# A change to a kernel

A Trainium2 kernel in raw Bass. Each change is traced through the code before it is run; then its result is given, and at the end why.

## The inputs

From the reference program:

~~~python
D_MODEL = 1024
BATCH = 1
SEQ = 256
DEPTH = 4
DEC_BATCH = 1
DEC_SEQ = 64
PAST_LEN = 128
CHUNK = 64
N_MIXERS = 3
N_A = (DEPTH + 2) // 3
N_B = (DEPTH + 1) // 3
N_C = DEPTH // 3
NORM_EPS = 1e-6
ROPE_THETA = 500000.0
Q_BLOCK = 128
A_HEADS = 16
A_HEAD_DIM = 64
A_KV_HEADS = 2
A_ROT = A_HEAD_DIM // 4
IDX_HEADS = 8
IDX_DIM = 64
IDX_ROT = IDX_DIM // 4
TOPK_MAX = 256
A_O_Q = A_HEADS * A_HEAD_DIM
A_O_K = A_O_Q + A_KV_HEADS * A_HEAD_DIM
A_O_V = A_O_K + A_KV_HEADS * A_HEAD_DIM
A_O_QI = A_O_V + IDX_HEADS * IDX_DIM
A_O_KI = A_O_QI + IDX_DIM
A_IN = A_O_KI + IDX_HEADS
B_HEAD_DIM = 64
B_HEADS = D_MODEL // B_HEAD_DIM
B_DECAY_LORA = 64
B_ICL_LORA = 64
B_GATE_LORA = 128
B_GN_EPS = 64e-5
C_HEADS = 16
C_NOPE = 64
C_ROPE = 32
C_V = 64
C_Q_RANK = 512
C_KV_RANK = 256
C_IN = C_Q_RANK + C_KV_RANK + C_ROPE
D_FF = 2816
CONV_W = 3
kernel_name = 'hybrid_dsa_rwkv7_mla_convffn_step'
F32 = jnp.float32
~~~

The reference program's inputs, by name, type and shape:

~~~text
x_prompt: float32 [1, 256, 1024]
x_sample: float32 [1, 64, 1024]
cache_a_k: float32 [2, 1, 128, 2, 64]
cache_a_v: float32 [2, 1, 128, 2, 64]
cache_a_idx: float32 [2, 1, 128, 64]
state_b_wkv: float32 [1, 1, 16, 64, 64]
state_b_shift: float32 [1, 1, 1024]
cache_c_latent: float32 [1, 1, 128, 256]
cache_c_rope: float32 [1, 1, 128, 32]
state_ffn_conv: float32 [4, 1, 2, 5632]
n_mix: float32 [4, 1024]
n_ffn: float32 [4, 1024]
n_final: float32 [1024]
a_w_in: float32 [2, 1024, 1864]
a_w_out: float32 [2, 1024, 1024]
b_mu: float32 [1, 6, 1024]
b_w_rkv: float32 [1, 3, 1024, 1024]
b_w0: float32 [1, 1024]
b_w1: float32 [1, 1024, 64]
b_w2: float32 [1, 64, 1024]
b_a0: float32 [1, 1024]
b_a1: float32 [1, 1024, 64]
b_a2: float32 [1, 64, 1024]
b_g1: float32 [1, 1024, 128]
b_g2: float32 [1, 128, 1024]
b_k_k: float32 [1, 1024]
b_k_a: float32 [1, 1024]
b_r_k: float32 [1, 16, 64]
b_ln_w: float32 [1, 1024]
b_ln_b: float32 [1, 1024]
b_w_out: float32 [1, 1024, 1024]
c_w_in: float32 [1, 1024, 800]
c_g_q: float32 [1, 512]
c_g_kv: float32 [1, 256]
c_w_uq: float32 [1, 512, 1536]
c_w_ukv: float32 [1, 256, 2048]
c_w_out: float32 [1, 1024, 1024]
f_w_up: float32 [4, 1024, 5632]
f_w_conv: float32 [4, 3, 5632]
f_b_conv: float32 [4, 5632]
f_w_down: float32 [4, 2816, 1024]
~~~

## The kernel

This version passes the check below. Parts that the changes do not touch are left out, as marked.

~~~python
from contextlib import ExitStack
import numpy as np
import concourse.bass as bass
from concourse import mybir
F32 = mybir.dt.float32
F32R = mybir.dt.float32r
ALU = mybir.AluOpType
ACT = mybir.ActivationFunctionType
D, KD = 1024, 8
SEQ, DEC, PAST = 256, 64, 128
T = DEC + SEQ
KEYS = PAST + T
# ... lines 13 to 16 left out
PAIRS = 8
# ... lines 18 to 41 left out
def constants():
# ... lines 43 to 51 left out
    def tables(rot):
        half = rot // 2
        inv = np.float32(500000.0) ** (-np.arange(half, dtype=np.float32) / np.float32(half))
        ang = (pos[:, None] * inv[None, :]).astype(np.float32)
        return np.cos(ang).T, np.sin(ang).T
    def rotate(rot, base, n, m):
        p = np.zeros((n, m), np.float32)
        half = rot // 2
# ... lines 60 to 107 left out
        self.kind, self.idx, self.kt, self.w, self.loads, self.chunks = kind, idx, kt, w, loads, chunks
# ... lines 109 to 114 left out
def build(nc, i_, o_):
# ... lines 116 to 118 left out
    def cols(w, c0, n, k0=0, kt=None):
        kt = kt or w.shape[0] // 128
# ... lines 121 to 125 left out
    for layer in range(DEPTH):
        mixer, inst = layer % 3, layer // 3
# ... lines 128 to 175 left out
    with ExitStack() as ctx:
# ... lines 177 to 188 left out
        def sem(name):
# ... lines 190 to 218 left out
        def C(name, rows=128):
# ... lines 220 to 242 left out
        PT = take("PT", [128, 1024])
# ... lines 244 to 250 left out
        KIT = take("KIT", [128, KEYS])
        QIT = take("QIT", [128, 4, T])
# ... lines 253 to 261 left out
        relu = take("relu", [128, 2, 576])
# ... lines 263 to 286 left out
        LATH, LATL = (t[:, 4 * T:4 * T + 2 * KEYS].rearrange("p (k n) -> p k n", k=2) for t in (XHf, XLf))
# ... lines 288 to 290 left out
        MX = take("MX", [128, KD, T])
        R = take("R", [128, KD, T])
        K = take("K", [128, KD, T])
        VV = take("VV", [128, KD, T])
        LW = take("LW", [128, KD, T])
        A = take("A", [128, KD, T])
# ... lines 297 to 312 left out
        SLOT_B, PART_B = 4 * SLOT, 2048
        early, late = raw_at + SLOT_B * OUT0, raw_at + SLOT_B * (1 - OUT0)
        MT, Md, Mo, P0 = (chunk_parts(nm, early + PART_B * z) for z, nm in enumerate(("MT", "Md", "Mo", "P0")))
        N1, N2, N3, IQT = (chunk_parts(nm, late + PART_B * z) for z, nm in enumerate(("N1", "N2", "N3", "IQT")))
        spots = [[raw_at + SLOT_B * (2 * part + (OUT0 if odd else 1 - OUT0)) + PART_B * z for part in (1, 2) for z in range(4)]
                 for odd in range(2)]
        NT, RBT, RKT, BTt, KTt, VTt = ([chunk_parts(f"{nm}{par}", spots[par][z]) for par in range(2)]
                                       for z, nm in enumerate(("NT", "RBT", "RKT", "BTt", "KTt", "VTt")))
        DT, HT = chunk_parts("DT", spots[0][6]), chunk_parts("HT", spots[0][7])
        SSi = chunk_parts("SSi", spots[1][6])
        RH, X1, U, Z0, Z1 = (chunk_parts(nm, over + PART_B * z) for z, nm in enumerate(("RH", "X1", "U", "Z0", "Z1")))
        Z = [Z0, Z1]
        lw_at = over + 6 * size([128, KD, T])
        state_s, state_p, YC, YS, YN = (chunk_parts(nm, lw_at + PART_B * z)
# ... lines 327 to 331 left out
        psum = [ctx.enter_context(nc.psum_tensor(f"bank{b}", [128, 512], F32)) for b in range(8)]
        w_raw = [sem("w_raw0"), sem("w_raw1")]
        (w_hi, w_lo, mm_done, con_in, vec_in, x_in, cache_in, stored) = map(
            sem, "w_hi w_lo mm_done con_in vec_in x_in cache_in stored".split())
        (vt_ready, v_copied, xt_ready, x_done, sq_done, ssq_done, ms_done, rms_done, xn_done) = map(
            sem, "vt_ready v_copied xt_ready x_done sq_done ssq_done ms_done rms_done xn_done".split())
        (u_evac, c2_done, hist_done, ust_done, ffn_step, silu_done, g_done, ust_turned, ust_copied) = map(
            sem, "u_evac c2_done hist_done ust_done ffn_step silu_done g_done ust_turned ust_copied".split())
        (tile_evac, perm_done, cos_done, rope_done, turned, turned_in, rows_out, dots_done, relu_done, score_done,
         mask_done, mask_copied) = map(sem, ("tile_evac perm_done cos_done rope_done turned turned_in rows_out dots_done "
                                             "relu_done score_done mask_done mask_copied").split())
        (qk_done, max_done, exp_done, prob_done, pt_turned, pt_act, pt_dve, pv_done, oh_done, ol_done) = map(
            sem, "qk_done max_done exp_done prob_done pt_turned pt_act pt_dve pv_done oh_done ol_done".split())
        rows_turned = sem("rows_turned")
        (dve_c, act_c, pool_c, pads_set, y_turned, y_copied, xh_done, rstd_done, u_raw, cosr_done, rows_scaled) = map(
            sem, "dve_c act_c pool_c pads_set y_turned y_copied xh_done rstd_done u_raw cosr_done rows_scaled".split())
# ... lines 348 to 353 left out
        norm_of, k_ = {}, 1
        for layer in range(DEPTH):
            norm_of[layer, "mix"] = k_ - 1
            if layer % 3 == 2:
                norm_of[layer, "cq"], norm_of[layer, "ckv"] = k_, k_ + 1
                k_ += 2
            norm_of[layer, "ffn"] = k_
            k_ += 2
        norm_final = k_ - 1
        x_norms = [j for j, (_, n) in enumerate(NORMS) if n == 8]
        xs_of = {j: s for s, j in enumerate(x_norms)}
# ... lines 365 to 377 left out
            GAIN[norm_of[layer, "ffn"]] = ("n_ffn", layer)
        GAIN[norm_final] = ("n_final", 0)
        TILES = ((0, 64), (64, 128), (192, 128))
        (mix_done, rkv_evac, lora_in, lora_mid, lora_act, lora_out, lora_evac, shift_set, shift_turned, shift_out) = map(
            sem, "mix_done rkv_evac lora_in lora_mid lora_act lora_out lora_evac shift_set shift_turned shift_out".split())
        (lw_done, cc_done, decay_done, lwp_done, prev_done, kk_raw, kk_sq, hs_done, hs_root, bonus_in, bonus_out, rec_ready) = map(
            sem, "lw_done cc_done decay_done lwp_done prev_done kk_raw kk_sq hs_done hs_root bonus_in bonus_out rec_ready".split())
        (state_in, rec_pe, rec_act, rec_dve, p0_done, iqt_done, y_sq, y_var, y_root, y_normed, y_parts) = map(
            sem, "state_in rec_pe rec_act rec_dve p0_done iqt_done y_sq y_var y_root y_normed y_parts".split())
        state_stored, gate_done = sem("state_stored"), sem("gate_done")
# ... lines 388 to 413 stand in the diff
        ACT_AT = {key: z + 1 for z, key in enumerate(key for key in PE_ORDER if key[0] not in ON_DVE)}
        def bank_of(name, c):
            return psum[(PE_AT[name, c] - 1) % 8]
        def bank(name, c):
            return bank_of(name, c)[:, :].rearrange("p (q n) -> p q n", q=PAIRS)
        def taken(eng, name, c):
            if name in ON_DVE:
                eng.wait_ge(rec_dve, DVE_AT[name, c])
            else:
                eng.wait_ge(rec_act, ACT_AT[name, c])
        def over_pairs(name):
# ... lines 425 to 430 stand in the diff
        @block.sync
        def _(sp):
            sp.dma_start(con[:, :], i_["const"]).then_inc(con_in, 16)
            xs, xp = i_["x_sample"][0], i_["x_prompt"][0]
# ... lines 435 to 437 left out
            def load(n, f=None, i=None):
                s = slabs[n]
                for dst, src in s.loads:
                    sp.dma_start(raw[n % 2][:, 0:s.kt * s.w].rearrange("p (k w) -> p k w", w=s.w)[:, :, dst:dst + src.shape[2]],
# ... lines 442 to 447 left out
            while n < N:
                s = slabs[n]
                if s.kind == "up":
                    layer = s.layer
                    w = i_["f_w_up"][layer]
# ... lines 453 to 460 left out
                else:
                    wait_free(n)
                    if s.kind == "out" and s.layer == 1 and s.idx == 0:
                        sp.wait_ge(rec_pe, PE_AT["q", CHUNKS - 1])
# ... lines 465 to 471 left out
        r_, e_, q_, w_ = 0, 0, 0, 0
# ... lines 473 to 485 left out
        def _(pool):
# ... lines 487 to 515 left out
            def rope_cos(q, t_count, table, rows=128):
# ... lines 517 to 520 left out
                pool.tensor_tensor(qcos[0:rows, q % 2, :], qraw[0:rows, q % 2, :], table, ALU.mult).then_inc(cos_done, 1)
# ... lines 522 to 553 left out
            def pool_rwkv(layer):
# ... lines 555 to 568 left out
                state = i_["state_b_wkv"][0, 0].rearrange("(q e) i j -> e i q j", e=2)
                for e in range(2):
                    pool.dma_start(SSi[64 * e:64 * e + 64, :, :], state[e]).then_inc(state_in, 16)
# ... lines 572 to 579 left out
                    return pool.tensor_tensor(dst[:, :, :], src[:, :, :], over_pairs("eye"), ALU.add)
# ... lines 581 to 585 left out
                plus_eye(P0, MT).then_inc(p0_done, 1)
                for c in range(CHUNKS):
                    taken(pool, "qT", c)
                    plus_eye(IQT, N2).then_inc(iqt_done, 1)
                    if c + 1 < CHUNKS:
                        taken(pool, "mT", c + 1)
                        plus_eye(P0, MT).then_inc(p0_done, 1)
# ... lines 593 to 598 left out
            def pool_mla(layer):
# ... lines 600 to 602 left out
                pool.dma_start(cl[:, :], i_["cache_c_latent"][0, 0]).then_inc(cache_in, 16)
                pool.dma_start(cr[:, 64:96], i_["cache_c_rope"][0, 0]).then_inc(cache_in, 16)
# ... lines 605 to 623 left out
            for layer in range(DEPTH):
                mixer, inst = layer % 3, layer // 3
                if mixer == 0:
                    if inst:
                        pool.wait_ge(x_done, 8 * xs_of[norm_of[layer, "mix"]] + 8)
                    for dup in range(2):
                        for g in range(2):
                            pool.dma_start(ck[:, g, dup, :], i_["cache_a_k"][inst, 0, :, g, :]).then_inc(cache_in, 16)
                        pool.dma_start(ci[:, dup, :], i_["cache_a_idx"][inst, 0]).then_inc(cache_in, 16)
                    pool.dma_start(Vc[:, :], i_["cache_a_v"][inst, 0].rearrange("p g d -> p (g d)")).then_inc(cache_in, 16)
# ... lines 634 to 649 left out
                    pool.wait_ge(mask_done, inst + 1)
# ... lines 651 to 671 left out
        def _(pe):
# ... lines 673 to 678 left out
            def product(out, n, c0, xh, xl, m=128, start=True, stop=True, before=None):
                wh, wl = parts(n)
                kt = slabs[n].kt
                for k in range(kt):
# ... lines 683 to 687 left out
                    last = pe.matmul(out, b, xh(k), start=False, stop=(stop and k == kt - 1))
                last.then_inc(mm_done, 1)
# ... lines 690 to 705 left out
            for k in range(KD):
                if k >= 2:
                    pe.wait_ge(x_done, k - 1)
                for z, (c, n_) in enumerate(TILES):
                    last = turn(psum[k % 2][:, c:c + n_], xin[0:n_, z, k * 128:(k + 1) * 128])
                last.then_inc(xt_ready, 1)
            def qk(q, qt, kt_of, kdim):
# ... lines 713 to 718 left out
                for e in range(2):
                    last = pe.matmul(psum[5][64 * e:64 * e + 64, 0:192], qt(e)[:, 0:64], kt_of(e)[:, 0:192], start=True, stop=True)
                last.then_inc(qk_done, 1)
# ... lines 722 to 734 left out
            def values(q, vals):
# ... lines 736 to 749 left out
                for e in range(2):
                    vs = vals(e)[1]
                    last = pe.matmul(outs[e][:, 0:64], vs, PT[0:64, 896 + 64 * e:960 + 64 * e], start=False, stop=True,
                                     skip_group_check=True)
                last.then_inc(pv_done, 1)
# ... lines 755 to 765 left out
            def ffn(layer):
# ... lines 767 to 784 left out
                def down(m, j, first):
                    for half in range(2):
                        pe.wait_ge(w_lo, m * 2 + (d0 + half + 1))
                        if half == 0 and not first:
                            pe.wait_ge(x_done, m + (xb - 1))
                        if first:
                            pe.wait_ge(g_done, F0 + 11 * (half + 1))
# ... lines 792 to 795 left out
                for z in range(2):
                    last = turn(psum[6][0:88, 128 * z:128 * z + 128], ust[:, z, :, :].rearrange("p r c -> p (r c)"))
                last.then_inc(ust_turned, 1)
# ... lines 799 to 804 left out
            def dsa(layer):
                inst, s0, jn = layer // 3, first_slab[layer, "mix"], norm_of[layer, "mix"]
# ... lines 807 to 835 left out
                pe.wait_ge(rows_scaled, inst + 1)
                for z, (c, n_) in enumerate(TILES):
                    b = psum[(6, 7, 4)[z]]
                    for g in range(2):
                        turn(b[0:n_, 64 * g:64 * g + 64], KT[0:64, g, PAST + c:PAST + c + n_])
                    turn(b[0:n_, 128:256], VTf[:, c:c + n_])
                    turn(b[0:n_, 256:320], KIT[0:64, PAST + c:PAST + c + n_])
                    turn(b[0:n_, 320:448], WIf[:, c:c + n_]).then_inc(rows_turned, 1)
# ... lines 844 to 858 stand in the diff
                def pair_qk(p):
                    pe.wait_ge(rope_done, Rb + 8 + p)
                    if p == 0:
                        pe.wait_ge(relu_done, 8 * inst + 8)
# ... lines 863 to 865 left out
                for p in range(PAIRS):
# ... lines 867 to 873 left out
                    g = slice(64 * (p // 4), 64 * (p // 4) + 64)
                    values(Q + p, lambda e: (Vc[:, g], Vt[0:64, 0, g], Vt[:, 1, g], Vt[:, 2, g]))
                mixer_out(layer, lambda k: OH[:, k, :], lambda k: OL[:, k, :], lambda: pe.wait_ge(ol_done, Q + PAIRS))
            def pe_rwkv(layer):
# ... lines 878 to 889 left out
                for a in range(3):
                    r_ = (slice(0, 64), slice(64, 128), slice(0, 128))[a]
                    c_ = (slice(0, 64), slice(64, 128), slice(128, 256))[a]
                    pe.wait_ge(mix_done, 4 + a)
                    for k in range(KD):
                        last = pe.matmul(psum[4 + a][r_, 0:T], L1[:, k, c_], MX[:, k, :], start=(k == 0), stop=(k == KD - 1))
                    last.then_inc(lora_mid, 1)
                    pe.wait_ge(lora_act, a + 1)
                    for m in range(KD):
# ... lines 899 to 901 left out
                        pe.matmul(psum[i % 4][:, 0:T], L2[r_, int(a == 2), 128 * m:128 * m + 128], (LTg if a == 2 else LT)[r_, :],
# ... lines 903 to 906 left out
                        free(k)
                        pe.matmul(psum[k % 4][:, 0:T], C("headsum"), src[:, k, :], start=True, stop=True).then_inc(hs_done, 1)
                pe.wait_ge(lora_evac, 24)
                head_sums(XX, 0, lambda k: pe.wait_ge(kk_sq, 1), lambda k: k < 4 or pe.wait_ge(hs_root, k - 3))
# ... lines 911 to 1035 stand in the diff
                E, Rb, Q = E0[layer], R0[layer], Q0[layer]
                for t in range(7):
                    n = s0 + min(t // 2, 2)
                    ready(n)
                    if t >= 2:
# ... lines 1041 to 1066 left out
                for j in range(2):
# ... lines 1068 to 1070 left out
                    for st, c in enumerate((0, 128, 192, 320)):
# ... lines 1072 to 1074 left out
                        for k in range(2):
# ... lines 1076 to 1078 left out
                            last = pe.matmul(b[:, 0:512], LATL[:, k, c:c + 128], vh, start=False, stop=(k == 1))
                        last.then_inc(mm_done, 1)
# ... lines 1081 to 1127 left out
            for k in range(KD):
# ... lines 1129 to 1131 left out
                for z, (c, n_) in enumerate(TILES):
                    last = turn(psum[k % 2][0:n_, 128 * z:128 * z + 128], xn[:, k % 2, c:c + n_])
                last.then_inc(y_turned, 1)
        @block.scalar
        def _(act):
# ... lines 1137 to 1259 left out
            def dsa(layer):
                inst, s0 = layer // 3, first_slab[layer, "mix"]
# ... lines 1262 to 1264 left out
                def evac(t):
                    if t in firsts:
                        split_hi(s0 + firsts[t] + 1)
                    if t == 0:
                        root(norm_of[layer, "mix"])
                    act.wait_ge(mm_done, done + t + 1)
                    if t == 2:
                        dst = WIf[:, :]
                    elif t == 4:
                        dst = VTf[:, :]
                    else:
                        r = Rb + A_ROPE.index(t)
                        if r >= 2:
                            act.wait_ge(perm_done, r - 1)
                            act.wait_ge(cos_done, r - 1)
                        dst = qraw[:, r % 2, :]
                    act.copy(dst, psum[0 if t >= 9 or t % 2 == 0 else 2][:, 0:T]).then_inc(tile_evac, 1)
                for t in range(9):
                    evac(t)
                for z, (c, n_) in enumerate(TILES):
                    act.wait_ge(rows_turned, ROWS_BEFORE[layer] + z + 1)
                    b = psum[(6, 7, 4)[z]]
                    act.copy(Ko[0:n_, z, :], b[0:n_, 0:128])
                    act.copy(Vt[0:n_, z, :], b[0:n_, 128:256])
                    act.copy(KIo[0:n_, z, :], b[0:n_, 256:320])
                    act.copy(WI[0:n_, z, :], b[0:n_, 440:448]).then_inc(rows_out, 1)
                for h in range(8):
# ... lines 1292 to 1299 stand in the diff
                exps(Q + 1)
                for p in range(PAIRS):
                    if p + EARLY < PAIRS:
                        evac(9 + EARLY + p)
# ... lines 1304 to 1308 left out
            def act_rwkv(layer):
# ... lines 1310 to 1313 left out
                for i in range(24):
# ... lines 1315 to 1317 left out
                    act.copy((R, K, VV)[i // 8][:, i % 8, :], psum[i % 4][:, 0:T]).then_inc(rkv_evac, 1)
                for a in range(3):
                    r_ = (slice(0, 64), slice(64, 128), slice(0, 128))[a]
                    act.wait_ge(lora_mid, a + 1)
                    act.activation((LTg if a == 2 else LT)[r_, :], psum[4 + a][r_, 0:T], (ACT.Tanh, ACT.Copy, ACT.Sigmoid)[a]
                                   ).then_inc(lora_act, 1)
                    for m in range(KD):
                        act.wait_ge(lora_out, 8 * a + m + 1)
                        ps = psum[(8 * a + m) % 4][:, 0:T]
                        if a < 2:
                            act.activation((LW, A)[a][:, m, :], ps, ACT.Sigmoid, bias=vcol(("b_w0", "b_a0")[a], m)).then_inc(lora_evac, 1)
# ... lines 1329 to 1336 left out
                act.activation(XX[:, :, :], MX[:, :, :], ACT.Square).then_inc(kk_sq, 1)
# ... lines 1338 to 1340 left out
                def evac(name, c, dst):
                    act.wait_ge(rec_pe, PE_AT[name, c])
                    act.copy(dst[:, :, :], bank(name, c)).then_inc(rec_act, 1)
                def y_squares(c):
                    taken(act, "y", c)
                    act.activation(YS[:, :, :], YC[:, :, :], ACT.Square).then_inc(y_sq, 1)
                def y_roots(c):
                    act.wait_ge(y_var, c + 1)
                    act.activation(yroot[:, :], vsum[:, :], ACT.Sqrt, bias=C("eps")[:, 1:2], scale=1.0 / 64).then_inc(y_root, 1)
                evac("s0", 0, Z[0])
                evac("vt", 0, VTt[0])
# ... lines 1352 to 1391 stand in the diff
                E, Rb, Q = E0[layer], R0[layer], Q0[layer]
                done = done_after[s0 - 1]
                nq, nkv = norm_of[layer, "cq"], norm_of[layer, "ckv"]
                def evac(e_, dst, rows, cols_, b):
                    act.wait_ge(mm_done, done + e_ + 1)
                    act.copy(dst, psum[b][0:rows, 0:cols_]).then_inc(tile_evac, 1)
# ... lines 1398 to 1409 left out
                for z, (c, n_) in enumerate(TILES):
# ... lines 1411 to 1451 left out
        def _(dve):
# ... lines 1453 to 1480 left out
            def rope(q, dst, rows=128):
# ... lines 1482 to 1484 left out
                dve.tensor_tensor(dst, qcos[0:rows, q % 2, :], qsin[0:rows, :], ALU.add).then_inc(rope_done, 1)
# ... lines 1486 to 1574 left out
            def dsa(layer):
                inst, s0 = layer // 3, first_slab[layer, "mix"]
# ... lines 1577 to 1591 left out
                dve.wait_ge(turned, inst + 1)
                dve.tensor_copy(KT[:, :, 0:PAST], psum[3][:, 0:256].rearrange("p (g n) -> p g n", g=2))
                dve.tensor_copy(KIT[:, 0:PAST], psum[3][:, 256:384]).then_inc(turned_in, 1)
                parts = ((0, 128, 0, 128), (1, 128, 128, 384), (2, 64, 384, 576))
                wi_of = (1, 2, 0)
                for h in range(8):
                    dve.wait_ge(relu_done, 8 * inst + h + 1)
                    if h:
                        dve.wait_ge(score_done, 8 * inst + h)
# ... lines 1601 to 1608 left out
                dve.wait_ge(score_done, 8 * inst + 8)
# ... lines 1610 to 1626 left out
                dve.wait_ge(mask_done, inst + 1)
                dve.wait_ge(mask_copied, 16 * (inst + 1))
# ... lines 1629 to 1644 left out
            def dve_rwkv(layer):
# ... lines 1646 to 1662 left out
                for m, mu in enumerate((0, 2, 3)):
# ... lines 1664 to 1667 left out
                    dve.tensor_tensor(XL[:, :, :], MX[:, :, :], XH[:, :, :].bitcast(F32), ALU.subtract).then_inc(mix_done, 1)
# ... lines 1669 to 1697 left out
                chain(dve.tensor_tensor(MX[:, :, :], MX[:, :, :], XX[:, :, :], ALU.mult))
                for k in range(KD):
                    dve.scalar_tensor_tensor(out=XX[:, k, :], in0=R[:, k, :], scalar=vcol("b_r_k", k), in1=K[:, k, :],
                                             op0=ALU.mult, op1=ALU.mult).then_inc(bonus_in, 1)
                chain(dve.tensor_tensor(A[:, :, :], MX[:, :, :], A[:, :, :], ALU.mult))
                for k in range(KD):
                    dve.wait_ge(hs_done, 8 + k + 1)
                    dve.tensor_tensor(XX[:, k, :], psum[k % 4][:, 0:T], VV[:, k, :], ALU.mult).then_inc(bonus_out, 1)
                dve.wait_ge(decay_done, 1)
                dve.tensor_copy(Dend[:, :, :], T1[:, :, 63:T:64])
                dve.tensor_tensor(A[:, :, :], A[:, :, :], T2[:, :, :], ALU.mult)
                dve.tensor_tensor(K[:, :, :], K[:, :, :], T2[:, :, :], ALU.mult)
                dve.tensor_tensor(R[:, :, :], R[:, :, :], T1[:, :, :], ALU.mult)
                dve.wait_ge(prev_done, 1)
                f_ = [t[:, :, :].rearrange("p k n -> p (k n)") for t in (MX, LW)]
                dve.scalar_tensor_tensor(out=f_[0], in0=f_[0], scalar=-1.0, in1=f_[1], op0=ALU.mult, op1=ALU.mult).then_inc(rec_ready, 1)
                dve.wait_ge(rec_ready, 1)
                def done(ins):
                    ins.then_inc(rec_dve, 1)
                def ready(name, c):
                    dve.wait_ge(rec_pe, PE_AT[name, c])
                    return bank(name, c)
                def masked(name, c, dst, mask):
# ... lines 1721 to 1731 stand in the diff
                    if c == 1:
                        done(dve.tensor_tensor(new[:, :, :], b_, end, ALU.mult))
                    else:
                        chain(dve.tensor_tensor(new[:, :, :], b_, Z[c % 2][:, :, :], ALU.add))
                        done(dve.tensor_tensor(new[:, :, :], new[:, :, :], end, ALU.mult))
                def centre(c):
                    b_ = ready("y", c)
                    chain(dve.tensor_reduce(ysum[:, :], b_, mybir.AxisListType.X, ALU.add))
                    done(dve.scalar_tensor_tensor(out=YC[:, :, :], in0=over_rows(ysum[:, :]), scalar=-1.0 / 64, in1=b_,
                                                  op0=ALU.mult, op1=ALU.add))
                def variance(c):
                    dve.wait_ge(y_sq, c + 1)
                    dve.tensor_reduce(vsum[:, :], YS[:, :, :], mybir.AxisListType.X, ALU.add).then_inc(y_var, 1)
                def normalise(c):
                    dve.wait_ge(y_root, c + 1)
                    chain(dve.reciprocal(yinv[:, :], yroot[:, :]))
                    dve.tensor_tensor(YN[:, :, :], YC[:, :, :], over_rows(yinv[:, :]), ALU.mult).then_inc(y_normed, 1)
                def gated_rows(c):
                    cols_ = slice(64 * c, 64 * c + 64)
                    ins = dve.tensor_tensor(YS[:, :, :], ready("yt", c), G[:, :, cols_], ALU.mult)
                    done(ins)
                    dve.wait_ge(rec_dve, DVE_AT["yt", c])
                    chain(dve.tensor_tensor(YS[:, :, :], YS[:, :, :], XX[:, :, cols_], ALU.add))
                    chain(dve.tensor_copy(YH[:, :, cols_], YS[:, :, :]))
                    dve.tensor_tensor(YL[:, :, cols_], YS[:, :, :], YH[:, :, cols_].bitcast(F32), ALU.subtract).then_inc(y_parts, 1)
# ... lines 1757 to 1790 stand in the diff
                mixer_out(layer)
            def dve_mla(layer):
                s0 = first_slab[layer, "mix"]
                E, Rb, Q = E0[layer], R0[layer], Q0[layer]
# ... lines 1795 to 1865 left out
def kernel(**inputs):
# ... lines 1867 to 1876 left out
    for name, shape in _OUTS:
        outs[name] = nc.dram_tensor(f"out_{name}", shape, F32, kind="ExternalOutput").ap()
# ... lines 1879 to 1881 left out
~~~

## The check

Each version is built for the chip and then run in the instruction-level simulator with its race detector on. The run must end, and the outputs must be finite and agree with the reference within bounds. A version can fail by a data race, a semaphore race, a deadlock, NaN or inf, wrong values, a read of memory that it has not written, or a refusal by the build. The simulator fills memory that was never written with NaN and refuses most reads of bytes that still belong to an earlier tile.

## Change 1, to the kernel above

~~~diff
--- before.py
+++ after.py
@@ -388,26 +388,28 @@
         (placed, cqn_done, lat_parts, mla_turned, mla_cached, kc_rope, latf_done) = map(
             sem, "placed cqn_done lat_parts mla_turned mla_cached kc_rope latf_done".split())
         CHUNKS = 5
-        PE_ORDER = [("s0", 0)] + [(nm, 0) for nm in ("vt", "mT", "m", "bt", "kt", "nT")]
+        PE_ORDER = [(nm, 0) for nm in ("s0", "vt", "mT", "m", "bt", "kt", "nT")]
         for c in range(CHUNKS + 1):
-            inv = c < CHUNKS
-            PE_ORDER += [(nm, c) for nm in ("m2", "m2T") if inv]
-            PE_ORDER += [("rhs", c - 1)] if c else []
-            PE_ORDER += [(nm, c) for nm in ("rb", "p2", "m4", "m4T") if inv]
-            PE_ORDER += [("x1", c - 1)] if c else []
-            PE_ORDER += [(nm, c) for nm in ("rk", "p4", "m8") if inv]
-            PE_ORDER += [("u", c - 1)] if c else []
+            inv, more, d, e = c < CHUNKS, c + 1 < CHUNKS, c - 1, c + 1
+            PE_ORDER += [("m2", c), ("m2T", c)] if inv else []
+            PE_ORDER += [("rhs", d)] if c else []
+            PE_ORDER += [("m4", c), ("rb", c), ("m4T", c), ("rk", c), ("p2", c)] if inv else []
+            PE_ORDER += [("x1", d)] if c else []
+            PE_ORDER += [("nT", e)] if more else []
+            PE_ORDER += [("m8", c), ("p4", c)] if inv else []
+            PE_ORDER += [("u", d)] if c else []
             PE_ORDER += [("p8", c)] if inv else []
-            if c:
-                PE_ORDER += [("z", c - 1), ("y", c - 1)]
-            PE_ORDER += [(nm, c) for nm in ("qT", "q") if inv]
-            PE_ORDER += [(nm, c + 1) for nm in ("mT", "m") if c + 1 < CHUNKS]
+            PE_ORDER += [("y", d), ("z", d)] if c else []
+            PE_ORDER += [("qT", c)] if inv else []
+            PE_ORDER += [("mT", e)] if more else []
+            PE_ORDER += [("q", c)] if inv else []
+            PE_ORDER += [("m", e)] if more else []
+            PE_ORDER += [("zt", d)] if d in (0, CHUNKS - 1) else []
+            PE_ORDER += [("vt", e)] if more else []
             PE_ORDER += [("q2", c)] if inv else []
-            PE_ORDER += [(nm, c + 1) for nm in ("vt", "bt") if c + 1 < CHUNKS]
-            PE_ORDER += [("zt", c - 1)] if c - 1 in (0, CHUNKS - 1) else []
-            PE_ORDER += [("yt", c - 1)] if c else []
+            PE_ORDER += [("bt", e), ("kt", e)] if more else []
             PE_ORDER += [("h", c)] if inv else []
-            PE_ORDER += [(nm, c + 1) for nm in ("kt", "nT") if c + 1 < CHUNKS]
+            PE_ORDER += [("yt", d)] if c else []
         ON_DVE = ("mT", "m", "nT", "rb", "rk", "p2", "p4", "p8", "h", "z", "y", "yt")
         PE_AT = {key: z + 1 for z, key in enumerate(PE_ORDER)}
         DVE_AT = {key: z + 1 for z, key in enumerate(key for key in PE_ORDER if key[0] in ON_DVE)}
@@ -425,6 +427,7 @@
             return C(name).rearrange("p (o n) -> p o n", o=1).to_broadcast([128, PAIRS, CHUNK])
         def over_rows(t):
             return t.rearrange("p (q o) -> p q o", o=1).to_broadcast([128, PAIRS, CHUNK])
+        DOT_BANKS = ((0, 1), (2, 7), (3, 5), (4, 6))
         vec_loads = [0]
         STORES_AT = {}
         block = ctx.enter_context(nc.Block())
@@ -844,15 +847,19 @@
                 pe.wait_ge(rope_done, Rb + 7)
                 pe.wait_ge(turned_in, inst + 1)
                 pe.wait_ge(rows_out, ROWS_BEFORE[layer] + 3)
-                for h in range(8):
-                    if h >= 2:
-                        pe.wait_ge(relu_done, 8 * inst + h - 1)
-                    r_ = slice(64 * (h % 2), 64 * (h % 2) + 64)
-                    q_, k_ = QIT[r_, h // 2, :], KIT[r_, :]
-                    main, samp = psum[3 + h % 2], psum[5 + h % 2]
-                    pe.matmul(main[:, 0:128], q_[:, 64:192], k_[:, 192:320], start=True, stop=True)
-                    pe.matmul(main[:, 128:384], q_[:, 192:320], k_[:, 192:448], start=True, stop=True)
-                    pe.matmul(samp[0:64, 0:192], q_[:, 0:64], k_[:, 0:192], start=True, stop=True).then_inc(dots_done, 1)
+                for h2 in range(4):
+                    if h2 >= 2:
+                        pe.wait_ge(relu_done, 8 * inst + 2 * h2 - 2)
+                    rows = [slice(64 * e, 64 * e + 64) for e in range(2)]
+                    banks = [DOT_BANKS[(2 * h2 + e) % 4] for e in range(2)]
+                    for e in range(2):
+                        pe.matmul(psum[banks[e][0]][:, 0:128], QIT[rows[e], h2, 64:192], KIT[rows[e], 192:320], start=True, stop=True)
+                    for e in range(2):
+                        pe.matmul(psum[banks[e][0]][:, 128:384], QIT[rows[e], h2, 192:320], KIT[rows[e], 192:448], start=True, stop=True)
+                    for e in range(2):
+                        pe.matmul(psum[banks[e][1]][0:64, 0:192], QIT[rows[e], h2, 0:64], KIT[rows[e], 0:192], start=True, stop=True
+                                  ).then_inc(dots_done, 1)
+                pe.wait_ge(relu_done, 8 * inst + 6)
                 for p in range(EARLY):
                     project(9 + p)
                     perm(7 + p)
@@ -911,125 +918,135 @@
                 pe.wait_ge(hs_root, 8)
                 head_sums(XX, 8, lambda k: pe.wait_ge(bonus_in, k + 1), lambda k: k < 4 or pe.wait_ge(bonus_out, k - 3))
                 pe.wait_ge(bonus_out, 8)
-                def heads(name, c, *terms):
+                def part(name, c, lhs, rhs, crossed, opens=True, closes=True):
                     z = PE_AT[name, c] - 1
-                    if z >= 8:
+                    if opens and z >= 8:
                         taken(pe, *PE_ORDER[z - 8])
-                    out = bank_of(name, c)
+                    return bank_of(name, c), lhs, rhs, crossed, opens, closes
+                def together(*parts_):
                     for q in range(PAIRS):
-                        for w, (lhs, rhs) in enumerate(terms):
-                            for e in range(2):
-                                r_ = slice(64 * e, 64 * e + 64)
-                                last = pe.matmul(out[r_, 64 * q:64 * q + 64], lhs(r_, q), rhs(r_, q), start=(w == 0),
-                                                 stop=(w == len(terms) - 1), skip_group_check=True)
-                    last.then_inc(rec_pe, 1)
+                        for out, lhs, rhs, crossed, opens, closes in parts_:
+                            for half in range(2):
+                                i_, o = slice(64 * half, 64 * half + 64), 64 * (half ^ crossed)
+                                last = pe.matmul(out[o:o + 64, 64 * q:64 * q + 64], lhs(i_, q), rhs(i_, q),
+                                                 start=opens and (closes or q == 0), stop=closes, skip_group_check=True)
+                            if closes and q == PAIRS - 1:
+                                last.then_inc(rec_pe, 1)
                 def of(t, c=None):
                     if c is None:
                         return lambda r_, q: t[r_, q, :]
                     return lambda r_, q: t[r_, q, 64 * c:64 * c + 64]
                 def eye(r_, q):
                     return ident[r_, r_]
-                def turn_v(c):
-                    heads("vt", c, (of(VV, c), eye))
-                def key_products(c):
-                    heads("mT", c, (of(A, c), of(MX, c)))
-                    heads("m", c, (of(MX, c), of(A, c)))
-                def turn_b(c):
-                    heads("bt", c, (of(A, c), eye))
-                def turn_k(c):
-                    heads("kt", c, (of(K, c), eye))
-                    heads("nT", c, (of(K, c), of(MX, c)))
-                def right_side(c):
-                    taken(pe, "nT", c)
-                    taken(pe, "vt", c)
-                    if c == 0:
-                        taken(pe, "s0", 0)
-                    if c > 1:
-                        taken(pe, "z", c - 1)
-                    state = ((of(MX, c), of(Z[c % 2])),) if c != 1 else ()
-                    heads("rhs", c, *state, (of(NT[c % 2]), of(VTt[c % 2])))
-                def step_x1(c):
-                    taken(pe, "rhs", c)
-                    heads("x1", c, (of(DT), of(RH)))
-                def step_u(c):
-                    taken(pe, "x1", c)
-                    taken(pe, "h", c)
-                    heads("u", c, (of(HT), of(X1)))
-                def state_and_rows(c):
-                    taken(pe, "u", c)
-                    taken(pe, "kt", c)
-                    taken(pe, "rk", c)
-                    par = c % 2
-                    heads("z", c, (of(BTt[par]), of(U)), (of(KTt[par]), of(VTt[par])))
-                    state = ((of(R, c), of(Z[par])),) if c != 1 else ()
-                    heads("y", c, *state, (of(RBT[par]), of(U)), (of(RKT[par]), of(VTt[par])))
-                def state_turn(c):
-                    taken(pe, "z", c)
-                    heads("zt", c, (of(Z[(c + 1) % 2]), eye))
-                def rows_turn(c):
-                    pe.wait_ge(y_normed, c + 1)
-                    heads("yt", c, (of(YN), eye))
                 pe.wait_ge(state_in, 32)
-                heads("s0", 0, (of(SSi), eye))
-                turn_v(0)
+                together(part("s0", 0, of(SSi), eye, 0))
+                together(part("vt", 0, of(VV, 0), eye, 1))
                 pe.wait_ge(rec_ready, 1)
-                key_products(0)
-                turn_b(0)
-                turn_k(0)
-                for c in range(CHUNKS):
-                    more = c + 1 < CHUNKS
-                    taken(pe, "m", c)
-                    heads("m2", c, (of(MT), of(Md)))
-                    heads("m2T", c, (of(Md), of(MT)))
-                    if c:
-                        right_side(c - 1)
-                    heads("rb", c, (of(A, c), of(R, c)))
-                    pe.wait_ge(p0_done, c + 1)
-                    taken(pe, "m2T", c)
-                    heads("p2", c, (of(N1), of(P0)))
-                    heads("m4", c, (of(N2), of(N1)))
-                    heads("m4T", c, (of(N1), of(N2)))
-                    if c:
-                        step_x1(c - 1)
-                    heads("rk", c, (of(K, c), of(R, c)))
-                    taken(pe, "p2", c)
-                    taken(pe, "m4T", c)
-                    heads("p4", c, (of(Md), of(N3)))
-                    heads("m8", c, (of(MT), of(Md)))
-                    if c:
-                        step_u(c - 1)
-                    taken(pe, "p4", c)
-                    taken(pe, "m8", c)
-                    heads("p8", c, (of(N1), of(P0)))
-                    if c:
-                        state_and_rows(c - 1)
-                    taken(pe, "p8", c)
-                    heads("qT", c, (of(Mo), of(DT)))
-                    heads("q", c, (of(DT), of(Mo)))
+                together(part("mT", 0, of(A, 0), of(MX, 0), 1))
+                together(part("m", 0, of(MX, 0), of(A, 0), 1))
+                together(part("bt", 0, of(A, 0), eye, 1))
+                together(part("kt", 0, of(K, 0), eye, 1))
+                together(part("nT", 0, of(K, 0), of(MX, 0), 1))
+                for c in range(CHUNKS + 1):
+                    inv, more, chained, d, e, par = c < CHUNKS, c + 1 < CHUNKS, c > 0, c - 1, c + 1, (c - 1) % 2
+                    stated = chained and d != 1
+                    def rhs_state():
+                        taken(pe, "z" if d else "s0", max(d - 1, 0))
+                        return part("rhs", d, of(MX, d), of(Z[par]), 1, closes=False)
+                    def rhs_values():
+                        taken(pe, "nT", d)
+                        taken(pe, "vt", d)
+                        return part("rhs", d, of(NT[par]), of(VTt[par]), 0, opens=not stated)
+                    def y_state():
+                        return part("y", d, of(R, d), of(Z[par]), 1, closes=False)
+                    if inv:
+                        taken(pe, "m", c)
+                        m2 = part("m2", c, of(MT), of(Md), 0)
+                        if stated:
+                            together(m2, rhs_state())
+                        else:
+                            together(m2)
+                        together(part("m2T", c, of(Md), of(MT), 0))
+                    elif stated:
+                        together(rhs_state())
+                    if chained:
+                        together(rhs_values())
+                    if inv:
+                        taken(pe, "m2T", c)
+                        together(part("m4", c, of(N2), of(N1), 0), part("rb", c, of(A, c), of(R, c), 1))
+                        together(part("m4T", c, of(N1), of(N2), 0), part("rk", c, of(K, c), of(R, c), 1))
+                        pe.wait_ge(p0_done, c + 1)
+                        together(part("p2", c, of(N1), of(P0), 0))
+                    if chained:
+                        taken(pe, "rhs", d)
+                        x1 = part("x1", d, of(DT), of(RH), 0)
+                        if more:
+                            together(x1, part("nT", e, of(K, e), of(MX, e), 1))
+                        else:
+                            together(x1)
+                    elif more:
+                        together(part("nT", e, of(K, e), of(MX, e), 1))
+                    if inv:
+                        taken(pe, "m4T", c)
+                        together(part("m8", c, of(MT), of(Md), 0))
+                        taken(pe, "p2", c)
+                        together(part("p4", c, of(Md), of(N3), 0))
+                    if chained:
+                        taken(pe, "x1", d)
+                        taken(pe, "h", d)
+                        together(part("u", d, of(HT), of(X1), 0))
+                    if inv:
+                        taken(pe, "p4", c)
+                        taken(pe, "m8", c)
+                        p8 = part("p8", c, of(N1), of(P0), 0)
+                        if stated:
+                            together(p8, y_state())
+                        else:
+                            together(p8)
+                    elif stated:
+                        together(y_state())
+                    if chained:
+                        taken(pe, "u", d)
+                        taken(pe, "kt", d)
+                        taken(pe, "rk", d)
+                        together(part("y", d, of(RBT[par]), of(U), 0, opens=not stated, closes=False),
+                                 part("z", d, of(BTt[par]), of(U), 1, closes=False))
+                        together(part("y", d, of(RKT[par]), of(VTt[par]), 0, opens=False),
+                                 part("z", d, of(KTt[par]), of(VTt[par]), 1, opens=False))
+                    if inv:
+                        taken(pe, "p8", c)
+                        qT = part("qT", c, of(Mo), of(DT), 0)
+                        if more:
+                            together(qT, part("mT", e, of(A, e), of(MX, e), 1))
+                            together(part("q", c, of(DT), of(Mo), 0), part("m", e, of(MX, e), of(A, e), 1))
+                        else:
+                            together(qT)
+                            together(part("q", c, of(DT), of(Mo), 0))
+                    if d in (0, CHUNKS - 1):
+                        taken(pe, "z", d)
+                        together(part("zt", d, of(Z[1 - par]), eye, 0))
                     if more:
-                        key_products(c + 1)
-                    taken(pe, "q", c)
-                    heads("q2", c, (of(N2), of(N3)))
-                    if more:
-                        turn_v(c + 1)
-                        turn_b(c + 1)
-                    if c == 1:
-                        state_turn(0)
-                    if c:
-                        rows_turn(c - 1)
-                    taken(pe, "q2", c)
-                    pe.wait_ge(iqt_done, c + 1)
-                    heads("h", c, (of(N1), of(IQT)))
-                    if more:
-                        turn_k(c + 1)
-                c = CHUNKS - 1
-                right_side(c)
-                step_x1(c)
-                step_u(c)
-                state_and_rows(c)
-                state_turn(c)
-                rows_turn(c)
-                taken(pe, "zt", c)
+                        together(part("vt", e, of(VV, e), eye, 1))
+                    if inv:
+                        taken(pe, "q", c)
+                        q2 = part("q2", c, of(N2), of(N3), 0)
+                        if more:
+                            together(q2, part("bt", e, of(A, e), eye, 1))
+                            together(part("kt", e, of(K, e), eye, 1))
+                        else:
+                            together(q2)
+                        taken(pe, "q2", c)
+                        pe.wait_ge(iqt_done, c + 1)
+                        h = part("h", c, of(N1), of(IQT), 0)
+                        if chained:
+                            pe.wait_ge(y_normed, d + 1)
+                            together(h, part("yt", d, of(YN), eye, 1))
+                        else:
+                            together(h)
+                    else:
+                        pe.wait_ge(y_normed, d + 1)
+                        together(part("yt", d, of(YN), eye, 1))
+                taken(pe, "zt", CHUNKS - 1)
                 mixer_out(layer, lambda k: YH[:, k, :], lambda k: YL[:, k, :], lambda: pe.wait_ge(y_parts, CHUNKS))
             def pe_mla(layer):
                 s0, jn = first_slab[layer, "mix"], norm_of[layer, "mix"]
@@ -1292,8 +1309,9 @@
                     act.wait_ge(dots_done, 8 * inst + h + 1)
                     if h >= 2:
                         act.wait_ge(score_done, 8 * inst + h - 1)
-                    act.activation(relu[:, h % 2, 0:384], psum[3 + h % 2][:, 0:384], ACT.Relu)
-                    act.activation(relu[0:64, h % 2, 384:576], psum[5 + h % 2][0:64, 0:192], ACT.Relu).then_inc(relu_done, 1)
+                    main, samp = DOT_BANKS[h % 4]
+                    act.activation(relu[:, h % 2, 0:384], psum[main][:, 0:384], ACT.Relu)
+                    act.activation(relu[0:64, h % 2, 384:576], psum[samp][0:64, 0:192], ACT.Relu).then_inc(relu_done, 1)
                 for p in range(EARLY):
                     evac(9 + p)
                 exps(Q)
@@ -1352,40 +1370,40 @@
                 evac("bt", 0, BTt[0])
                 evac("kt", 0, KTt[0])
                 for c in range(CHUNKS):
-                    par = (c + 1) % 2
+                    d, e, par = c - 1, c + 1, (c + 1) % 2
                     evac("m2", c, N1)
                     evac("m2T", c, N2)
                     if c:
-                        evac("rhs", c - 1, RH)
+                        evac("rhs", d, RH)
                     evac("m4", c, Md)
                     evac("m4T", c, MT)
                     if c:
-                        evac("x1", c - 1, X1)
+                        evac("x1", d, X1)
                     evac("m8", c, N1)
                     if c:
-                        evac("u", c - 1, U)
+                        evac("u", d, U)
                     evac("qT", c, N2)
                     if c:
-                        y_squares(c - 1)
+                        y_squares(d)
                     evac("q", c, N3)
+                    if c == 1:
+                        evac("zt", 0, state_s)
                     if c:
-                        y_roots(c - 1)
+                        y_roots(d)
+                    if c + 1 < CHUNKS:
+                        evac("vt", e, VTt[par])
                     evac("q2", c, N1)
                     if c + 1 < CHUNKS:
-                        evac("vt", c + 1, VTt[par])
-                        evac("bt", c + 1, BTt[par])
-                    if c == 1:
-                        evac("zt", 0, state_s)
-                    if c + 1 < CHUNKS:
-                        evac("kt", c + 1, KTt[par])
+                        evac("bt", e, BTt[par])
+                        evac("kt", e, KTt[par])
                 c = CHUNKS - 1
                 evac("rhs", c, RH)
                 split_hi(first_slab[layer, "out"])
                 evac("x1", c, X1)
                 evac("u", c, U)
                 y_squares(c)
+                evac("zt", c, state_p)
                 y_roots(c)
-                evac("zt", c, state_p)
                 mixer_out(layer)
             def act_mla(layer):
                 s0 = first_slab[layer, "mix"]
@@ -1721,11 +1739,13 @@
                     done(dve.tensor_tensor(dst[:, :, :], ready(name, c), over_pairs(mask), ALU.mult))
                 def added(name, c, dst, old):
                     done(dve.tensor_tensor(dst[:, :, :], ready(name, c), old[:, :, :], ALU.add))
-                def keys(c):
-                    masked("mT", c, MT, "mt_diag")
+                def off_and_on(c):
                     b_ = ready("m", c)
                     dve.tensor_tensor(Md[:, :, :], b_, over_pairs("m_diag"), ALU.mult)
                     done(dve.tensor_tensor(Mo[:, :, :], b_, over_pairs("m_off"), ALU.mult))
+                def keys(c):
+                    masked("mT", c, MT, "mt_diag")
+                    off_and_on(c)
                 def state_step(c):
                     b_, new = ready("z", c), Z[(c + 1) % 2]
                     end = over_rows(Dend[:, :, c])
@@ -1757,34 +1777,37 @@
                 keys(0)
                 masked("nT", 0, NT[0], "mt_strict")
                 for c in range(CHUNKS):
-                    more, par = c + 1 < CHUNKS, c % 2
+                    more, par, d = c + 1 < CHUNKS, c % 2, c - 1
                     masked("rb", c, RBT[par], "mt_incl")
+                    masked("rk", c, RKT[par], "mt_incl")
                     dve.wait_ge(p0_done, c + 1)
                     added("p2", c, N3, P0)
-                    masked("rk", c, RKT[par], "mt_incl")
+                    if more:
+                        masked("nT", c + 1, NT[1 - par], "mt_strict")
                     added("p4", c, P0, N3)
                     added("p8", c, DT, P0)
                     if c:
-                        state_step(c - 1)
-                        centre(c - 1)
-                        variance(c - 1)
+                        centre(d)
+                        state_step(d)
                     if more:
-                        keys(c + 1)
+                        masked("mT", c + 1, MT, "mt_diag")
                     if c:
-                        normalise(c - 1)
+                        variance(d)
+                    if more:
+                        off_and_on(c + 1)
+                    if c:
+                        normalise(d)
+                    dve.wait_ge(iqt_done, c + 1)
+                    added("h", c, HT, IQT)
                     if c == 1:
                         dve.wait_ge(gate_done, 1)
                     if c:
-                        gated_rows(c - 1)
-                    dve.wait_ge(iqt_done, c + 1)
-                    added("h", c, HT, IQT)
-                    if more:
-                        masked("nT", c + 1, NT[1 - par], "mt_strict")
+                        gated_rows(d)
                 c = CHUNKS - 1
                 dve.wait_ge(rec_pe, PE_AT["y", c - 1])
                 split_lo(first_slab[layer, "out"])
+                centre(c)
                 state_step(c)
-                centre(c)
                 variance(c)
                 normalise(c)
                 gated_rows(c)
~~~

### Trace

1. Hunks in order.
- `PE_ORDER` is rewritten. This moves the indices of `PE_AT`, `DVE_AT` and `ACT_AT` and the bank `(PE_AT-1) % 8`.
- `DOT_BANKS` is added: pairs (0,1), (2,7), (3,5), (4,6).
- The PE `dsa` dots go two heads at a time, with waits on `relu_done` +2, +4 and +6.
- PE recurrence: `heads` becomes `part`/`together`, with crossed halves and groups that open early. `wait_ge(p0_done)`, `iqt_done` and `y_normed` move.
- ACT relu reads the new banks.
- ACT recurrence evacuations are reordered (`zt`, `vt`, `bt`).
- DVE recurrence is reordered (`rk`, `nT`, `centre` before `state_step`, `variance`, `off_and_on`, `h`).

2. Dots. Is any bank rewritten before its relu? h2=0 takes heads 0,1 in banks 0,1,2,7, and h2=1 takes heads 2,3 in banks 3,5,4,6. h2=2 waits for `8*inst+2`, so heads 0 and 1 have been read. h2=3 waits for +4, so heads 2 and 3 have been read. ACT uses `DOT_BANKS[h % 4]`, the same map. The increments sit on each head's last matmul, and the Trainium skill's TensorE page says matmuls complete in program order, so the head's main bank is finished too.

3. Do the early projections strike dot banks? `evac` reads bank 0 for t >= 9. Head 4 held bank 0, and `wait_ge(relu_done, 8*inst + 6)` covers heads 0 to 5, hence banks 0,1,2,7. The banks of `perm` are left out. ACT relu for head 5 needs `score_done` for head 3, which depends on no later PE work, so there is no cycle.

4. Do the sequence numbers match? A middle trip of `PE_ORDER` is m2, m2T, rhs, m4, rb, m4T, rk, p2, x1, nT, m8, p4, u, p8, y, z, qT, mT, q, m, vt, q2, bt, kt, h, yt. `together` increments at q = 7 in argument order. `rhs` and `y` increment only in their closing part, after m2T and after p8 respectively. This agrees with the list.
- DVE filtered: rb, rk, p2, nT, p4, p8, y, z, mT, m, h, yt. The code gives exactly this, with `centre` for y and `state_step` for z.
- ACT filtered: m2, m2T, rhs, m4, m4T, x1, m8, u, qT, q, (zt), vt, q2, bt, kt. The code matches at c=1, with `zt` after q. At the end it is rhs, x1, u, zt, also equal.

5. Accumulation flags. An early-opening part has `start=opens and (closes or q == 0)`. At q=0 each half clears the bits of its own 64 partitions over the whole bank. q=1..7 then overwrite where bits are clear, and the closing part adds. At d=1, `rhs` opens and closes in one part, while `y` opens with RBT. Sums are right.

6. Crossed halves. `vt`, `bt`, `kt`, `mT`, `m`, `nT`, `rb` and `rk` go natural to swapped. Products among swapped operands use 0. State terms MX·Z and R·Z use 1 and land swapped, `z` uses 1 and returns to natural for Dend, and `yt` uses 1 and returns to natural for G. The layout is consistent if the masks are alike in both halves; their contents are left out.

7. Row tiles. At c=5, `rhs_state` ends with input rows 64-127 writing output 0-63. `rhs_values` then begins with rows 0-63 writing output 0-63 of the same bank, and its waits on nT and vt are old. The Trainium skill's PSUM page says different row tiles into one bank and quadrant at the same time collide. Whether the simulator models this between two PE instructions is not shown, so this is a possible hazard of class B.

8. Bank recycling, middle trips. With positions 27 on for the next trip: p2 (34) waits for yt (26), taken by DVE before the next rb. bt (49) waits for y (41), and z (42) waits for the previous p2 (34). Each predecessor is taken without needing later PE work. `y_roots` needs `variance`, which follows `mT` on DVE; PE issues mT with qT, before it needs the roots. No deadlock appears.

9. Removed and moved waits. Before, PE ran `pe.wait_ge(p0_done, c + 1)` ahead of p2, m4 and m4T. Now m4, rb, m4T and rk are issued first, and `pe.wait_ge(p0_done, c + 1)` stands only before p2. What did that wait protect? Pool does `plus_eye(P0, MT).then_inc(p0_done, 1)`, and `plus_eye` reads `src[:, :, :]`, that is MT. ACT does `evac("m4T", c, MT)`, which writes MT. Its only wait is `act.wait_ge(rec_pe, PE_AT[name, c])`.

10. Is there another path from the Pool read to the ACT write at c=0? Positions are s0 1, vt 2, mT 3, m 4, bt 5, kt 6, nT 7, m2 8, m2T 9, m4 10, rb 11, m4T 12.
- In the loop, PE before m4T waits for: m taken (DVE), m2T taken (ACT), and bank predecessors vt, mT, m, bt for m4, rb, m4T, rk (rk's `part` is made before m4T is issued).
- None of these involves Pool after its MT read.
- ACT's own earlier evacuations (m2, m2T, m4) wait on `rec_pe` only.
- DVE's `dve.wait_ge(p0_done, c + 1)` sits before p2. Neither m4T nor its evacuation depends on DVE's p2.
So Pool's read of MT(0) and ACT's write of MT are unordered.

11. Middle trip c=2. Pool performs IQT(1), then takes mT(2) and runs `plus_eye(P0, MT)`, giving `p0_done` 3. PE's earlier wait is `iqt_done` 2 for h(1), which precedes that P0 work on Pool. m4T(2) has predecessor kt(2) on ACT. Again nothing carries `p0_done` 3 to ACT. The same holds for c=4. Hidden Pool lines could only delay Pool; the ACT loop and its `evac` are printed and have no `p0_done` wait.

12. Neighbouring buffers. IQT reads N2; the next N2 write, evac m2T(c+1), follows h(c), which waited for `iqt_done`. DVE writes NT[1-par] after PE's nT, which follows the rhs that reads it. Pool rewrites P0 only after mT(c+1) is taken, and DVE's p8 addition comes before that. These are ordered.

13. Ranking. The MT pair is unordered by any semaphore in every chunk. A race detector that follows ordering should meet it in layer 1, chunk 0, whatever the timing. The row-tile overlap comes later and is less certain. Forecast: a data race on MT between Pool's identity add and ACT's evacuation of m4T.

Verdict before the run: it fails with a data race (chance of passing: 6 in 100).

### Result

The version failed with a data race.

~~~text
RaceCondition: Single-core race (core 0)
WRITE(MT_135) without proper synchronization with prior op READ(MT_135) which is Pool instruction #239, but this WRITE is only synchronized with Pool instructions through #212.
Prior Instruction I-1028 :  PL TensorTensor wait:S[rec_dve]>=1 out=[dt.float32@P0_138_set:[[512, 128], [1, 512]]] in=[dt.float32@MT_135_set:[[512, 128], [1, 512]], dt.float32@con_50_set+3168:[[3747, 128], [0, 8], [1, 64]]] op=AluOpType.add  update:S[p0_done]++1
Current Instruction I-11345 : ACT TensorCopy wait:S[rec_pe]>=12 out=[dt.float32@MT_135_set:[[512, 128], [1, 512]]] in=[dt.float32@bank3_set:[[512, 128], [1, 512]]]  update:S[rec_act]++1
~~~

## Trying a fix

Steps 9 and 10 of the trace found this fault. The message names Pool #239, the chunk 0 read of MT that updates `p0_done`, and the ACT copy from bank3 waiting for `rec_pe` 12, the `m4T` evacuation. PE must hold `m4T` behind `p0_done`; the wait moves ahead of it.

~~~diff
--- before.py
+++ after.py
@@ -975,6 +975,6 @@
                         taken(pe, "m2T", c)
                         together(part("m4", c, of(N2), of(N1), 0), part("rb", c, of(A, c), of(R, c), 1))
+                        pe.wait_ge(p0_done, c + 1)
                         together(part("m4T", c, of(N1), of(N2), 0), part("rk", c, of(K, c), of(R, c), 1))
-                        pe.wait_ge(p0_done, c + 1)
                         together(part("p2", c, of(N1), of(P0), 0))
                     if chained:
~~~

PE now sees `p0_done` at `c + 1` before it issues `m4T`, so the `rec_pe` count that releases ACT's write of MT carries Pool's read in every chunk, and `p2` stays covered. Pool needs the `mT` mask, the earlier `qT` evacuation and, before chunk 3's add, chunk 0's `zt` evacuation, all independent of this `m4T`, so no cycle arises. No index or bank moves. The remaining risk is a later fault that the first race hid, such as an overlap in left-out lines or the early-opened groups. Chance of passing: 85 in 100.

The patched version failed with a data race.

~~~text
PsumBankConflict: PSUM bank conflict (core 0): PE WRITE(bank5) and the earlier PE WRITE(bank5) both use PSUM bank 5, partitions 0-31, and nothing orders them: the earlier instruction is PE instruction #3561 and engine PE is only synchronized with PE instructions through #3495. PSUM collision: two Tensor Engine matmuls from different row tiles (stationary operands at SBUF partitions 64 and 0, tiling mode 64x64) write the same PSUM bank quadrant (partitions 0-63 and 0-63) without ordering. The PE array runs different row tiles of one tiling mode concurrently; on trn2 this is NRT error 1004 (PSUM_COLLISION) at 4 or more fp32 columns per matmul and silently wrong sums at 1-2 columns. Order the two with a semaphore wait, or put them on different banks. (neuron-cc's scheduler fences such pairs, in a pass concourse does not run; Tile serializes the accesses to each PSUM bank.)
[cut]
~~~

### A second try, on top of the first

The MT race is gone; the row-tile overlap that step 7 of the trace suspected now shows, earlier than the trip it named. The part of the message printed before its cut names bank 5, row tiles 64 and 0, and earlier write #3561, with PE synchronized only through #3495. `rhs` for chunk 0 is entry 30 of `PE_ORDER`, so bank 29 % 8 = 5. Its state part is crossed: rows 64-127 write partitions 0-63. `rhs_values` is not: rows 0-63 write there. Only `m2T` lies between, and no wait covers the state part. `y` repeats the slip: `y_state` is crossed, the RBT part is not, and `p8` increments before `y_state` ends. A repair must signal each state part's last matmul and wait on it; a separate semaphore leaves `rec_pe` counts intact. Chunk 1 has no state part.

~~~diff
--- before.py
+++ after.py
@@ -385,5 +385,5 @@
         (state_in, rec_pe, rec_act, rec_dve, p0_done, iqt_done, y_sq, y_var, y_root, y_normed, y_parts) = map(
             sem, "state_in rec_pe rec_act rec_dve p0_done iqt_done y_sq y_var y_root y_normed y_parts".split())
-        state_stored, gate_done = sem("state_stored"), sem("gate_done")
+        state_stored, gate_done, crossed_in = sem("state_stored"), sem("gate_done"), sem("crossed_in")
         (placed, cqn_done, lat_parts, mla_turned, mla_cached, kc_rope, latf_done) = map(
             sem, "placed cqn_done lat_parts mla_turned mla_cached kc_rope latf_done".split())
@@ -933,4 +933,5 @@
                             if closes and q == PAIRS - 1:
                                 last.then_inc(rec_pe, 1)
+                    return last
                 def of(t, c=None):
                     if c is None:
@@ -964,11 +965,13 @@
                         m2 = part("m2", c, of(MT), of(Md), 0)
                         if stated:
-                            together(m2, rhs_state())
+                            together(m2, rhs_state()).then_inc(crossed_in, 1)
                         else:
                             together(m2)
                         together(part("m2T", c, of(Md), of(MT), 0))
                     elif stated:
-                        together(rhs_state())
+                        together(rhs_state()).then_inc(crossed_in, 1)
                     if chained:
+                        if stated:
+                            pe.wait_ge(crossed_in, 2 * (d - (d > 1)) + 1)
                         together(rhs_values())
                     if inv:
@@ -1001,13 +1004,15 @@
                         p8 = part("p8", c, of(N1), of(P0), 0)
                         if stated:
-                            together(p8, y_state())
+                            together(p8, y_state()).then_inc(crossed_in, 1)
                         else:
                             together(p8)
                     elif stated:
-                        together(y_state())
+                        together(y_state()).then_inc(crossed_in, 1)
                     if chained:
                         taken(pe, "u", d)
                         taken(pe, "kt", d)
                         taken(pe, "rk", d)
+                        if stated:
+                            pe.wait_ge(crossed_in, 2 * (d - (d > 1)) + 2)
                         together(part("y", d, of(RBT[par]), of(U), 0, opens=not stated, closes=False),
                                  part("z", d, of(BTt[par]), of(U), 1, closes=False))
~~~

Each wait counts the state part's final matmul, and PE matmuls complete in order, so both row tiles are finished before the uncrossed part writes. For chunks 0, 2, 3 and 4 the counts are 1, 3, 5, 7 for `rhs` and 2, 4, 6, 8 for `y`. PE waits only on its own earlier work, so no cycle forms. Other parts sharing a bank keep one mapping or wait through `taken`. One more semaphore and faults in left-out lines are the remaining risks, judged small. Chance of passing: 85 in 100.

The patched version passed the check.

The run confirms both orders together in the simulator: `m4T` behind `p0_done`, and each crossed state part finished before the uncrossed part writes its bank. It was not run on a chip. The two patches together cure both faults and keep the new order and interleaving. They give up issuing `m4T` and `rk` ahead of the `p0_done` wait, and issuing the uncrossed parts of `rhs` and `y` behind their state parts without a wait. The printed part of the second message names only bank 5, that of `rhs` for chunk 0; that `y` has the same overlap rests on the code, since no run had the `rhs` waits without the `y` waits. The word "must" is too strong in both tries: ACT itself could wait for `p0_done` before it writes MT, and the second message also allows different banks.

## Why change 1 failed

For the first fault the rule comes from the code: ACT's write of MT must follow Pool's read. Before the change, `pe.wait_ge(p0_done, c + 1)` stood ahead of p2, m4 and m4T and supplied that order. A chip could be harmed (not run): engines run unsynchronized, so a late Pool add would take m4T values into P0.

For the second, the rule comes from the Trainium skill's PSUM page and the run: two matmuls from different row tiles of one tiling mode into one bank and quadrant need a wait or an explicit drain between them, although both are PE's. The old `heads` used one mapping of input half to output half for all terms of a group, so its row tiles never met in a quadrant.

The trace in hindsight. Steps 9 to 11 decided the first fault: the moved `p0_done` wait, with no other path from Pool's read to ACT's write. Step 10's list of waits omits s0, the bank predecessor of m2T, which ACT takes; it says nothing of Pool's read either.

Step 7 found the rule behind the second fault but looked only at `rhs` at c=5 and left open whether the simulator models it. The second run shows that it does. The overlap already stands in trip 1, where m2T between the two parts of `rhs` orders nothing, and `y` has it too.

Step 6 left the mask contents open, and step 3 the banks of `perm`; the pass of the patched version supports both, in the simulator only.

To carry over. When a reorder moves a cross-engine wait past matmuls, check every buffer that the evacuations of those matmuls overwrite. The wait may have protected another engine's read of that buffer as well as the operand it seems to serve. When matmuls from different row tiles of one tiling mode write one PSUM bank and quadrant, in one accumulation group or in two, order them with a wait or an explicit drain, or use different banks where the sums allow it.
